# A change to a kernel

A Trainium2 kernel in raw Bass. Each change is traced through the code before it is run; then its result is given, and at the end why.

## The inputs

From the reference program:

~~~python
D_MODEL = 1024
BATCH = 1
SEQ = 256
DEPTH = 1
HEAD_DIM = 64
Q_BLOCK = 128
EPS = 1e-6
NEG = -1e30
FORCE_SCORE = 1e4
SB_HEADS = 8
SB_W = SB_HEADS * HEAD_DIM
NSA_HEADS = 8
NSA_GROUPS = 2
NSA_HPG = NSA_HEADS // NSA_GROUPS
NSA_W = NSA_HEADS * HEAD_DIM
NSA_KV_W = NSA_GROUPS * HEAD_DIM
CMP_LEN = 32
CMP_STRIDE = 16
SEL_BLOCK = 64
SEL_TOPN = 4
WINDOW = 256
HGRN_HEADS = 4
HGRN_DK = 128
HGRN_DV = 128
HGRN_K_W = HGRN_HEADS * HGRN_DK
HGRN_V_W = HGRN_HEADS * HGRN_DV
HGRN_CHUNK = 64
N_BRANCH = 3
IN_SPLITS = (SB_W, SB_W, SB_W, NSA_W, 6 * NSA_KV_W, 3 * NSA_HEADS, HGRN_K_W, HGRN_K_W, HGRN_V_W, HGRN_V_W, N_BRANCH * D_MODEL)
IN_WIDTH = sum(IN_SPLITS)
PEER_HEADS = 8
PEER_NKEYS = 128
PEER_EXPERTS = PEER_NKEYS * PEER_NKEYS
PEER_TOPK = 16
PEER_QDIM = 128
PEER_TOK_CHUNK = 128
DEPTH_2 = 2
N_A_LAYERS = DEPTH_2 // 2
N_B_LAYERS = DEPTH_2 - N_A_LAYERS
D_FF = 256 * ((8 * D_MODEL // 3 + 255) // 256)
CONV_WIDTH = 3
N_HEADS = D_MODEL // (2 * HEAD_DIM)
def setup_inputs(seed=0):
    out = dict(first_inputs(seed))
    for name, value in second_inputs(seed + 1).items():
        if name != "x":
            out[name + "_2"] = value
    return out
def setup_inputs(seed=0):
    import zlib
    import numpy as np
    out = dict(_drawn_inputs(seed))
    spreads = {}
    factors = {'norm_mix': 3.025,
     'norm_ffn': 15.169,
     'hgrn_norm': 6.316,
     'g_kv_2': 3.285,
     'g_subln_2': 50.901,
     'nsa_cmp_pe': 5.588}
    for name, (base, spread) in spreads.items():
        noise = np.random.default_rng([zlib.crc32(name.encode()), seed]).standard_normal(out[name].shape)
        drawn = base * np.exp(spread * noise) if base else spread * noise
        out[name] = jnp.asarray(drawn.astype(out[name].dtype))
    for name, factor in factors.items():
        out[name] = (out[name] * factor).astype(out[name].dtype)
    return out
~~~

## The kernel

This version passes the check below. Parts that the changes do not touch are left out, as marked.

~~~python
from contextlib import ExitStack
import concourse.bass as bass
import concourse.mybir as mybir
import numpy as np
F32, F32R = mybir.dt.float32, mybir.dt.float32r
U32 = mybir.dt.uint32
ALU = mybir.AluOpType
ACT = mybir.ActivationFunctionType
AX = mybir.AxisListType
P = 128
T, D = 256, 1024
TT = T // P
KD = D // P
HD = 64
# ... lines 15 to 17 left out
SB_W = HG_W = 512
PAIRS = SB_W // P
# ... lines 20 to 22 left out
CMP_LEN, CMP_STRIDE = 32, 16
N_CMP = T // CMP_STRIDE - 1
CPAD = N_CMP + 1
HG_HEADS = 4
# ... lines 27 to 30 left out
PANEL = 2048
PC = 256
SLOTS = 3
PE_HEADS, PE_K, PE_KEYS = 8, 16, 128
GROUP = 4
# ... lines 36 to 39 left out
DIFF_HEADS = 8
# ... lines 41 to 43 left out
def plan_panels():
    plan = []
    def add(name, count, pieces=1, words=PANEL, banks=(0, 1)):
# ... lines 47 to 64 left out
        add(name, 1, banks=())
# ... lines 66 to 75 left out
PLAN = plan_panels()
NP = len(PLAN)
FIRST = {}
for _p, _e in enumerate(PLAN):
    FIRST.setdefault(_e[0], _p)
BANK = [e[3] for e in PLAN]
WORDS = [e[2] for e in PLAN]
LANDED = [16 * sum(PLAN[q][1] for q in range(p % SLOTS, p + 1, SLOTS)) for p in range(NP)]
EVAC = [sum(b is not None for b in BANK[:p]) for p in range(NP + 1)]
# ... lines 85 to 93 left out
CMP_AT = KD * 12
GAIN.update(mix=P, peer=P + KD, kv=P + 2 * KD)
TAPS = P + 3 * KD
GAIN["diff"] = TAPS + CONV_W * KD
KEYS_AT = GAIN["diff"] + 1
assert CMP_AT + CMP_LEN == P
NORMS = [("mix", 2, 1 / D, 1.0), ("hg", 8, 1 / 128, 1.0), ("peer", 2, 1 / D, 1.0), ("final", 2, 1 / D, 1.0),
# ... lines 101 to 104 left out
NIDX = {n: k for k, (n, *_) in enumerate(NORMS)}
# ... lines 106 to 112 left out
MERGE_STEP = 6
PT_AT = T + TT * (T // CMP_STRIDE)
SMALL_LOADS = 8
def build(nc, io):
    ctx = ExitStack()
    with ctx:
        place = {}
        def sb(name, shape, dt=F32):
            place[name] = -(-nc.sbuf_base // 32) * 32
            return ctx.enter_context(nc.sbuf_tensor(name, shape, dt))
        def over(name, shape, at, skip=0):
            return nc.alloc_sbuf_tensor_at(name, shape, F32, offset=place[at] + skip)
        def sem(name):
            return ctx.enter_context(nc.semaphore(name))
# ... lines 127 to 130 left out
        xn = sb("xn", [P, TT, D])
        xh = sb("xh", [P, KD, T], F32R)
        xl = sb("xl", [P, KD, T], F32R)
# ... lines 134 to 138 left out
        cols = sb("cols", [P, KEYS_AT + PE_KEYS])
# ... lines 140 to 143 left out
        ss = sb("ss", [P, len(NORMS), 16])
        rstd = sb("rstd", [P, len(NORMS), 16])
        iota16 = sb("iota16", [P, PE_K])
        ARENA = 16968
        arena = sb("arena", [P, ARENA])
        top = [0]
        def carve(*shape, at=None, dt=None):
            n = int(np.prod(shape))
            a = top[0] if at is None else at
            top[0] = a + n
            assert top[0] <= ARENA, (top[0], ARENA)
            v = arena[:, a:a + n]
            if dt is not None:
                v = v.bitcast(dt)
            if len(shape) == 2:
                v = v.rearrange("p (a b) -> p a b", a=shape[0])
            if len(shape) == 3:
                v = v.rearrange("p (a b c) -> p a b c", a=shape[0], b=shape[1])
            return v
# ... lines 163 to 169 left out
        mixer_base = top[0]
# ... lines 171 to 177 left out
        n_q = carve(PAIRS, T)
        n_cmp = carve(2, T)
        gate_rows = carve(T)
        cmp_blk = [carve(2, CMP_LEN // 2, N_CMP) for _ in range(2)]
        vc_rows = carve(N_CMP)
        k_lev = carve(LEVELS, T, at=nsa_base)
        gm_base = top[0]
        top[0] = max(top[0], nsa_base + PAIRS * T + 3 * T + 4 * CMP_LEN // 2 * N_CMP + N_CMP)
        n_ksel, n_kwin, n_vsel, n_vwin = carve(T), carve(T), carve(TT, P), carve(TT, P)
        n_gate = carve(TT, N_GATES)
        kc, vc = carve(CPAD), carve(2, HD)
        gm = [carve(4, T, at=gm_base + 4 * T * half) for half in range(2)]
        hg_g, hg_k = carve(TT, HG_W), carve(HG_HEADS, T)
        top[0] = mixer_base
        n_sc = [carve(BW) for _ in range(4)]
        n_pt = [carve(3, P) for _ in range(4)]
        n_scc = carve(2, TT, CPAD)
        n_ptc = carve(2, TT, P)
        n_mx, n_sum, n_coef = carve(4, TT), carve(4, TT), carve(4, TT)
# ... lines 197 to 203 stand in the diff
        a_m = [xn[:, t, :].rearrange("p (l t) -> p l t", l=LEVELS) for t in range(TT)]
        m_t = carve(KD, T, at=mixer_base - CMP_LEN * HD)
        m_tmp = [carve(4, T, at=nsa_base + 4 * T * half) for half in range(2)]
        top[0] = 0
        late = [(FIRST["ffn0"] + j) % SLOTS for j in (1, 2)]
        home = [carve(ROW) for _ in range(6)]
        rows = [over(f"rows{j}", [P, ROW], "oh", 4 * ROW * j)[:, :] for j in range(3)]
        rows += home[1:] + home[:1]
        rows += [raw[s][:, :] for s in late]
        rows += [over(f"rows_{w}{s}", [P, ROW], f"{w}{s}")[:, :] for w in ("hi", "lo") for s in late]
        rows.append(over("rows_xh", [P, ROW], "xh")[:, :])
        EARLY = 2
        assert len(rows) == PE_K and place["ol"] == place["oh"] + 4 * 3 * PAIRS * T and place["al"] == place["ah"] + 4 * 2 * T
# ... lines 217 to 249 left out
        ACC = ctx.enter_context(nc.psum_tensor("acc", [P, 4, 512], F32))
        def bank(b):
            return PS[:, b, :] if b < 4 else ACC[:, b - 4, :]
# ... lines 253 to 261 left out
        evacuated = sem("evacuated")
        tables = sem("tables")
        cols_turned, cols_ready = sem("cols_turned"), sem("cols_ready")
        sumsq = [sem(f"sumsq{t}") for t in range(TT)]
        rstd_ready = [sem(f"rstd_ready{t}") for t in range(TT)]
        rows_ready = [sem(f"rows_ready{t}") for t in range(TT)]
# ... lines 268 to 280 left out
        n_blk, n_kc, n_kc_ready, vc_copied = sem("n_blk"), sem("n_kc"), sem("n_kc_ready"), sem("vc_copied")
        n_scored, n_max = sem("n_scored"), sem("n_max")
        n_scaled, n_coef_ready = [sem(f"n_scaled{a}") for a in range(2)], sem("n_coef_ready")
        n_exp, n_turned, n_pt_ready, n_out = sem("n_exp"), sem("n_turned"), sem("n_pt_ready"), sem("n_out")
        n_chain = sem("n_chain")
        c_scored, c_shift, c_exp, c_scaled = sem("c_scored"), sem("c_shift"), sem("c_exp"), sem("c_scaled")
        h_sig, h_silu, h_lev, h_chain = sem("h_sig"), sem("h_silu"), sem("h_lev"), sem("h_chain")
        h_scored, h_masked, h_cross, h_out, h_o_ready = sem("h_scored"), sem("h_masked"), sem("h_cross"), sem("h_out"), sem("h_o_ready")
        h_zero = sem("h_zero")
        m_added, m_mul = sem("m_added"), sem("m_mul")
        m_hi, m_lo = sem("m_hi"), sem("m_lo")
# ... lines 292 to 322 left out
        def _(sp):
# ... lines 324 to 350 left out
            for b, name in enumerate(("w_branch_sb", "w_branch_nsa", "w_branch_hgrn")):
# ... lines 352 to 354 left out
                for half in range(2):
# ... lines 356 to 358 left out
                    for a in range(2):
                        src = (w.rearrange("(a i d) n -> a d i n", a=2, d=HD) if b == 1 else
# ... lines 361 to 405 left out
        def _(pool):
# ... lines 407 to 419 left out
            def norm_tile(name, t):
# ... lines 421 to 424 left out
                pool.wait_ge(*{"hg": (hg_sq, TT * HG_HEADS), "diff": (df_sq, TT * DIFF_HEADS)}.get(name, (sumsq[t], SUMS[name])))
                g.tensor_scalar(m, m, scale / factor ** 2, EPS / factor ** 2, ALU.mult, ALU.add).then_inc(rstd_step, 1)
                rstd_steps[0] += 1
                pool.wait_ge(rstd_step, rstd_steps[0])
                g.tensor_tensor(rs, m, minus_half[:, c], ALU.pow).then_inc(rstd_ready[t], 1)
# ... lines 430 to 445 left out
            pat = [[P, TT], [-CMP_STRIDE, CPAD]]
            table(g.iota(dist_c, pat, base=1 - CMP_LEN, channel_multiplier=1, allow_small_or_imprecise_dtypes=True))
            select(dist_c, pat, 1 - CMP_LEN, 1, ALU.is_ge, FAR)
            table(g.memset(valid_c, 1.0))
            select(valid_c, pat, 1 - CMP_LEN, 1, ALU.is_ge, 0.0)
# ... lines 451 to 460 left out
            assert steps[0] == N_TABLES and sb_tables_done == SB_TABLES, (steps[0], sb_tables_done)
            g.memset(vc, 0.0).then_inc(n_kc_ready, 1)
            g.memset(kc, 0.0).then_inc(n_kc_ready, 1)
            g.dma_start(gb[:, 0:HG_W], io["hgrn_norm"].partition_broadcast(P).rearrange("p a n -> p (a n)")).then_inc(spread_loaded, 16)
            pool.wait_ge(n_kc, 1)
# ... lines 466 to 472 stand in the diff
                      "p0": io["g_norm_2"][0, 1:2], "pc": io["g_norm_2"][0, 3:4], "p1": io["g_norm_2"][0, 5:6],
                      "p2": io["g_norm_2"][1, 1:2], "pa": io["g_norm_2"][1, 3:4],
                      "p3": io["g_norm_2"][1, 5:6]}
            gain_free = {"peer": (h_silu, 4), "final": (gain_used, TT), "p0": (x_updated, X_AT["final"])}
            for k, (name, _) in enumerate(POSTS[1:]):
                gain_free[name] = (gain_used, TT * (k + 2))
            def load_gain(name):
                pool.wait_ge(*gain_free[name])
                src = spread[name]
                g.dma_start(gb[:, 0:src.shape[1]], src.partition_broadcast(P).rearrange("p a n -> p (a n)")).then_inc(spread_loaded, 16)
            load_gain("peer")
            norm("peer")
            def gather(n):
                pool.wait_ge(idx_ready, n + 1)
                for r in range(GROUPS):
# ... lines 488 to 491 left out
                    own = slice(r * GROUP, (r + 1) * GROUP)
                    g.tensor_copy(idx_now[:, own], pe_idx[:, bass.ds(n * PE_K + r * GROUP, GROUP)]).then_inc(idx_copied, 1)
# ... lines 494 to 522 left out
            pool.wait_ge(evacuated, EVAC[FIRST["o"]])
            def stage_diff(i):
                for b in range(2):
                    h = 2 * i + b
                    wait(pool, df_scored, 2 * h - 2)
                    for dst, src in ((df_qs, df_q), (df_ks, df_k)):
                        g.tensor_copy(dst[:, b, :], src[:, bass.ds(h, 1), :].rearrange("p a t -> p (a t)")).then_inc(df_staged, 1)
# ... lines 530 to 537 left out
        def _(act):
            def split(p, m=0, i=0):
                s = p % SLOTS
                act.wait_ge(raw_ready[s], along(LANDED, p, m, i))
                wait(act, panel_used, p + m * i - (SLOTS - 1))
                nc.scalar.activation(hi[s][:, 0:WORDS[p]], raw[s][:, 0:WORDS[p]], ACT.Copy).then_inc(hi_done, 1)
            def evac(p, out, func=ACT.Copy, scale=1.0, in_=None, m=0, i=0):
                act.wait_ge(panel_used, p + m * i + 1)
                nc.scalar.activation(out, bank(BANK[p]) if in_ is None else in_, func, scale=scale).then_inc(evacuated, 1)
# ... lines 547 to 555 left out
            for dst, src in small:
                act.dma_start(dst, src).then_inc(cols_loaded, 16)
            def norm_rows(name):
                k = NIDX[name]
                wait(act, turned, XBASE[name])
                nc.scalar.activation(xn[:, 0, :], x[:, 0, :], ACT.Square, accum_out=ss[:, k, 0:1]).then_inc(sumsq[0], 1)
                act.wait_ge(rstd_ready[1], k + 1)
                nc.scalar.activation(xn[:, 1, :], x[:, 1, :], ACT.Copy, scale=rstd[:, k, 1:2]).then_inc(rows_ready[1], 1)
            def turn(name, out, gain):
                for b in range((SEND[name] - SBASE[name]) // 2):
                    if name in XBASE:
                        act.wait_ge(turned, XBASE[name] + b + 1)
                    src = ACC[:, b, :].rearrange("p (k t) -> p k t", k=2)
                    if gain is None:
                        nc.scalar.activation(out[:, 2 * b:2 * b + 2, :], src, ACT.Copy).then_inc(turned_hi, 2)
                        continue
                    for j in range(2):
                        c = GAIN[gain] + (2 * b + j if gain != "diff" else 0)
# ... lines 574 to 586 stand in the diff
                return v[:, 2 * j:2 * j + 2, :].rearrange("p a t -> p (a t)")
            def token_bank(p):
                return bank(BANK[p]).rearrange("p (t n) -> p t n", t=TT)
            def step_sb(p):
                split(p + 2)
                j, kind = divmod(p, 3)
                if kind == 0:
                    evac(p, flat(sb_q, j), scale=HD ** -0.5)
                elif kind == 1:
                    evac(p, flat(sb_k, j))
                else:
                    evac(p, sb_v[:, :, j * PC:(j + 1) * PC], in_=token_bank(p))
            q0, c0, g0 = FIRST["nsa_q"], FIRST["nsa_kv"], FIRST["nsa_gate"]
            def step_nsa(p):
                split(p + 2)
                if p < c0:
                    evac(p, flat(n_q, p - q0), scale=HD ** -0.5)
                elif p == c0:
                    evac(p, n_cmp.rearrange("p a t -> p (a t)"))
                else:
# ... lines 607 to 610 left out
                    nc.scalar.activation(v_, b[:, T:2 * T].rearrange("p (t n) -> p t n", t=TT), ACT.Copy).then_inc(evacuated, 1)
            def step(p):
                step_sb(p) if p < q0 else step_nsa(p)
            def sb_pair(i):
                for a in range(2):
# ... lines 616 to 618 left out
                    nc.scalar.activation(sb_u[a], z, ACT.Sigmoid, scale=-1.0).then_inc(sb_sig, 1)
                    nc.scalar.activation(sb_p[a], z, ACT.Sigmoid).then_inc(sb_sig, 1)
                step(3 + 2 * i)
                for a in range(2):
                    act.wait_ge(sb_turned, 2 * i + a + 1)
                    wait(act, sb_out, 2 * i + a - 1)
                    nc.scalar.activation(sb_pt[a].rearrange("p a b -> p (a b)"), bank(6 + a)[:, 0:3 * P], ACT.Copy).then_inc(sb_pt_ready, 1)
                step(4 + 2 * i)
                act.wait_ge(sb_out, 2 * i + 2)
                nc.scalar.activation(oh[:, 0, i:i + 1, :], bank(3)[:, 0:T].rearrange("p (a t) -> p a t", a=1), ACT.Copy).then_inc(o_hi, 1)
# ... lines 629 to 635 left out
            nc.scalar.activation(n_gate, bank(BANK[g0])[:, T:T + TT * N_GATES].rearrange("p (t n) -> p t n", t=TT), ACT.Copy).then_inc(gate_ready, 1)
            def nsa_exp(h, a):
                for br in range(2):
                    u = 2 * br + a
                    act.wait_ge(n_max, 2 * h + br + 1)
                    for t in range(TT):
                        nc.scalar.activation(n_sc[u][:, KEYS[t]], n_sc[u][:, KEYS[t]], ACT.Exp, bias=n_mx[:, u, t:t + 1],
                                             accum_out=n_sum[:, u, t:t + 1]).then_inc(n_exp, 1)
# ... lines 644 to 646 left out
            def nsa_turned(h, a):
                wait(act, n_out, h - 1)
                act.wait_ge(n_turned, 3 * h + 1)
                nc.scalar.activation(n_pt[a].rearrange("p a b -> p (a b)"), bank(0)[:, 0:3 * P], ACT.Copy).then_inc(n_pt_ready, 1)
                act.wait_ge(n_turned, 3 * h + 2)
                nc.scalar.activation(n_pt[2 + a][:, 0:2].rearrange("p a b -> p (a b)"), bank(2)[:, T:2 * T], ACT.Copy).then_inc(n_pt_ready, 1)
                act.wait_ge(n_turned, 3 * h + 3)
                nc.scalar.activation(n_pt[2 + a][:, 2], bank(3)[:, PT_AT:PT_AT + P], ACT.Copy).then_inc(n_pt_ready, 1)
                nc.scalar.activation(n_ptc[0:CPAD, a].rearrange("p t s -> p (t s)"), bank(3)[0:CPAD, 0:TT * P], ACT.Copy).then_inc(n_pt_ready, 1)
            def nsa_out(i):
                act.wait_ge(n_out, 2 * i + 2)
                nc.scalar.activation(oh[:, 1, i:i + 1, :], bank(2)[:, 0:T].rearrange("p (a t) -> p a t", a=1), ACT.Copy).then_inc(o_hi, 1)
            h0, m0 = FIRST["hg"], FIRST["merge"]
            def evac_hg(p):
                j, kind = divmod(p - h0, 4)
                if kind < 2:
                    evac(p, flat((hg_q, hg_f)[kind], j))
                else:
                    evac(p, (hg_i, hg_g)[kind - 2][:, :, j * PC:(j + 1) * PC], in_=token_bank(p))
            def gate_evac(p):
                b, j = divmod(p - m0, MERGE_STEP)
                wait(act, m_mul, 2 * (b - 1) + j // 2 + 1)
                evac(p, flat(gm[j // 2], j % 2), func=ACT.Sigmoid)
# ... lines 670 to 673 left out
            nc.scalar.activation(kc[:, 0:N_CMP], bank(2)[:, 0:N_CMP], ACT.Copy)
            nc.scalar.activation(vc_rows, bank(3)[:, 0:N_CMP], ACT.Copy).then_inc(vc_copied, 1)
            split(h0 + 2)
            evac_hg(h0)
            act.wait_ge(n_kc, 2)
            nc.scalar.activation(vc[0:N_CMP, :, :], bank(2)[0:N_CMP, T:T + P].rearrange("p (g d) -> p g d", g=2), ACT.Copy).then_inc(n_kc_ready, 1)
            def nsa_pair(i):
                act.wait_ge(n_coef_ready, i + 1)
                for br in range(2):
                    for t in range(TT):
                        nc.scalar.activation(n_sc[2 * br][:, KEYS[t]], n_sc[2 * br][:, KEYS[t]], ACT.Copy, scale=n_coef[:, 2 * br, t:t + 1])\
                            .then_inc(n_scaled[0], 1)
                for a in range(2):
                    nsa_exp_cmp(2 * i + a, a)
# ... lines 688 to 713 stand in the diff
                act.wait_ge(h_scored, i + 1)
                wait(act, h_out, i)
                nc.scalar.activation(a_x, bank(3)[:, 0:P], ACT.Copy).then_inc(h_cross, 1)
                if i % 2:
# ... lines 718 to 723 stand in the diff
                                         accum_out=ss[:, NIDX["hg"], i + t * HG_HEADS:i + t * HG_HEADS + 1]).then_inc(hg_sq, 1)
# ... lines 725 to 731 stand in the diff
                split(p + 2)
                if BANK[p] is not None:
# ... lines 734 to 742 stand in the diff
            norm_rows("peer")
            turn("peer", xh, "peer")
            def best_exp(n):
                act.wait_ge(best_ready, n + 1)
                nc.scalar.activation(pe_exp[:, bass.ds(n * PE_K, PE_K)], pe_best, ACT.Exp, bias=pe_nb,
                                     accum_out=pe_sum[:, bass.ds(n, 1)]).then_inc(exp_done, 1)
            p0 = FIRST["peer_q"]
            for j in range(4):
# ... lines 751 to 756 left out
                own = slice(j % 2 * 2 * P, (j % 2 + 1) * 2 * P)
                for a in range(2):
                    nc.scalar.activation(pe_sc[:, a, 2 * j:2 * j + 2, :].rearrange("p h k -> p (h k)"), ACC[:, 2 * a + j // 2, own],
                                         ACT.Copy).then_inc(pe_sc_ready, 1)
            def weights(n):
                for r in range(GROUPS):
                    own = slice(r * GROUP, (r + 1) * GROUP)
                    act.wait_ge(u_used, PE_K * n + GROUP * (r + 1))
                    nc.scalar.activation(pe_gelu[:, own], pe_h[:, own], ACT.Gelu).then_inc(gelu_done, 1)
                    act.wait_ge(act_ready, GROUPS * n + r + 1)
                    for k in range(r * GROUP, (r + 1) * GROUP):
                        wait(act, v_used, PE_K * n + k + 1 - DIAGS)
                        nc.scalar.activation(diag[:, k % DIAGS, :], ident[:, :], ACT.Copy, scale=pe_act[:, k:k + 1]).then_inc(diag_ready, 1)
# ... lines 770 to 777 left out
            def ffn(f):
                p0 = FIRST[f"ffn{f}"]
                last = p0 + 3 * FF_STEPS - 1
                def silu(p, m=0, r=0):
                    act.wait_ge(panel_used, p + m * r + 1)
                    act.wait_ge(evacuated, along(EVAC, p, m, r))
                    nc.scalar.activation(ff_s.rearrange("p f t -> p (f t)"), bank(BANK[p]), ACT.Silu).then_inc(evacuated, 1)
                def upper(p, down_done, m=0, r=0, out=ah[:, :, :]):
                    act.wait_ge(evacuated, along(EVAC, p, m, r) + 2)
                    act.wait_ge(panel_used, down_done)
                    nc.scalar.activation(out, ff_a, ACT.Copy).then_inc(ff_hi, 1)
# ... lines 789 to 805 left out
            def post(name, panels):
                k, after = NIDX[name], dict(POSTS)[name]
                for t in range(TT):
                    act.wait_ge(*((branch_half, [n for n, _ in POSTS].index(name) + 1) if t == 0 else (panel_used, panels)))
                    act.wait_ge(sumsq[1 - t], SUMS[name] - 1 + t)
                    nc.scalar.activation(sq_dump, ACC[:, 2 * t:2 * t + 2, :].rearrange("p b n -> p (b n)"), ACT.Square,
                                         accum_out=ss[:, k, t:t + 1]).then_inc(sumsq[t], 1)
# ... lines 813 to 816 left out
                act.wait_ge(sumsq[1], SUMS[after] - 1)
                nc.scalar.activation(sq_dump, x[:, 0, :], ACT.Square, accum_out=ss[:, k, 0:1]).then_inc(sumsq[0], 1)
                act.wait_ge(rstd_ready[0], k + 1)
                nc.scalar.activation(xn[:, 0, :], x[:, 0, :], ACT.Copy, scale=rstd[:, k, 0:1]).then_inc(rows_ready[0], 1)
# ... lines 821 to 826 left out
            def conv(j):
# ... lines 828 to 833 left out
                nc.scalar.activation(yh[:, bass.ds(2 * j, 2), :], cv_z, ACT.Copy).then_inc(cv_hi, 1)
# ... lines 835 to 858 left out
            def diff_exp(h, b):
                for c in range(2):
                    u = 2 * b + c
                    act.wait_ge(df_max, 2 * h + c + 1)
                    for t in range(TT):
                        nc.scalar.activation(df_sc[u][:, KEYS[t]], df_sc[u][:, KEYS[t]], ACT.Exp, bias=df_mx[:, u, t:t + 1],
                                             accum_out=df_sum[:, u, t:t + 1]).then_inc(df_exp, 1)
            def diff_turned(h, b):
                act.wait_ge(df_turned, h + 1)
                wait(act, df_out, h - 1)
                nc.scalar.activation(df_pt[b].rearrange("p n t -> p (n t)"), bank(b)[:, 0:3 * P], ACT.Copy).then_inc(df_pt_ready, 1)
            def diff_out(h, b):
                act.wait_ge(df_out, h + 1)
                for t in range(TT):
                    wait(act, df_sq, TT * (h - 2) + t + 1)
                    nc.scalar.activation(sq_dump[:, (TT * b + t) * P:(TT * b + t + 1) * P], bank(2 + b)[:, t * P:(t + 1) * P], ACT.Square,
                                         accum_out=ss[:, NIDX["diff"], bass.ds(h + t * DIFF_HEADS, 1)]).then_inc(df_sq, 1)
                nc.scalar.activation(df_o[:, :, bass.ds(h * P, P)], bank(2 + b)[:, 0:TT * P].rearrange("p (t e) -> p t e", t=TT),
                                     ACT.Copy).then_inc(df_o_ready, 1)
# ... lines 878 to 895 left out
        def _(dve):
# ... lines 897 to 902 left out
            def split(p, m=0, i=0):
                s = p % SLOTS
                dve.wait_ge(hi_done, p + m * i + 1)
                v.tensor_tensor(lo[s][:, 0:WORDS[p]], raw[s][:, 0:WORDS[p]], hi[s][:, 0:WORDS[p]].bitcast(F32), ALU.subtract).then_inc(lo_done, 1)
            def square(rows, dump, out):
                return v.scalar_tensor_tensor(out=dump, in0=rows, scalar=1.0, in1=rows, op0=ALU.mult, op1=ALU.mult, accum_out=out)
            def norm_rows(name):
                k = NIDX[name]
                wait(dve, turned, XBASE[name])
                square(x[:, 1, :], xn[:, 1, :], ss[:, k, 1:2]).then_inc(sumsq[1], 1)
                dve.wait_ge(rstd_ready[0], k + 1)
                v.tensor_scalar(xn[:, 0, :], x[:, 0, :], rstd[:, k, 0:1], None, ALU.mult).then_inc(rows_ready[0], 1)
            def turn(name, out_hi, out_lo, gain):
                for b in range((SEND[name] - SBASE[name]) // 2):
                    dve.wait_ge(turned_hi, SBASE[name] + 2 * b + 2)
                    src = ACC[:, b, :].rearrange("p (k t) -> p k t", k=2)
                    for j in range(2):
                        c = GAIN[gain] + (2 * b + j if gain != "diff" else 0) if gain else 0
                        s = cols[:, c:c + 1] if gain else 1.0
# ... lines 922 to 935 stand in the diff
                    for t in range(TT):
                        n = (t + 1) * P
                        v.tensor_tensor_scan(out=sb_e[a][t][:, 1:n + 1], data0=sb_u[a][:, KEYS[t]][:, ::-1], data1=zeros[:, 0:n], initial=1.0,
                                             op0=ALU.mult, op1=ALU.add).then_inc(sb_scan, 1)
                    dve.wait_ge(sb_scan, 4 * i + 2 * a + 2)
                    dve.wait_ge(sb_sig, 4 * i + 2 * a + 2)
                    wait(dve, sb_turned, 2 * i + a - 1)
# ... lines 943 to 948 stand in the diff
                v.tensor_tensor(ol[:, 0, i:i + 1, :], bank(3)[:, 0:T].rearrange("p (a t) -> p a t", a=1),
                                oh[:, 0, i:i + 1, :].bitcast(F32), ALU.subtract).then_inc(o_lo, 1)
            for i in range(PAIRS):
                sb_pair(i)
            SCORE_LINKS, SCALE_LINKS = 6, 4
# ... lines 954 to 958 left out
            def nsa_scores(h, i, a):
                wait(dve, n_turned, 3 * h - 3)
                slope = slopes[:, i + 4 * a:i + 4 * a + 1]
                for br in range(2):
                    u = 2 * br + a
                    dve.wait_ge(n_scored, 2 * h + br + 1)
                    then(v.scalar_tensor_tensor(out=n_sc[u], in0=dist.rearrange("p n s -> p (n s)"),
                                                scalar=slope, in1=bank(4 + 2 * a + br)[:, 0:BW], op0=ALU.mult, op1=ALU.add))
# ... lines 967 to 969 left out
            def nsa_scores_cmp(h, i, a):
                slope = slopes[:, i + 4 * a:i + 4 * a + 1]
                dve.wait_ge(c_scored, i + 1)
                wait(dve, n_turned, 6 * i)
# ... lines 974 to 976 left out
                v.tensor_tensor(n_scc[:, a], n_scc[:, a], c_mx[:, a, :].unsqueeze(2).to_broadcast([P, TT, CPAD]), ALU.subtract).then_inc(c_shift, 1)
            def nsa_scale(i):
# ... lines 979 to 991 left out
                then(v.tensor_reduce(c_sum, n_scc, AX.X, ALU.add))
                then(v.reciprocal(c_sum, c_sum))
                v.tensor_tensor(c_sum, c_sum, gates[:, 3 * i:3 * i + 1].rearrange("p r a t -> p (r a) t"), ALU.mult)
                then(v.tensor_tensor(n_scc, n_scc, valid_c.unsqueeze(1).to_broadcast([P, 2, TT, CPAD]), ALU.mult))
                v.tensor_tensor(n_scc, n_scc, c_sum.unsqueeze(3).to_broadcast([P, 2, TT, CPAD]), ALU.mult).then_inc(c_scaled, 1)
            def nsa_out(i):
# ... lines 998 to 1014 stand in the diff
                nsa_scores(a, 0, a)
            split(h0 + 1)
            split(h0 + 2)
            dve.wait_ge(gate_ready, 1)
            def hg_silu():
                dve.wait_ge(h_sig, 1)
                v.tensor_tensor(hg_q, hg_q, hg_k, ALU.mult).then_inc(h_silu, 1)
                dve.wait_ge(h_sig, 2)
                dve.wait_ge(h_silu, 1)
                v.tensor_scalar(hg_k, hg_f, -1.0, 1.0, ALU.mult, ALU.add).then_inc(h_silu, 1)
            def hg_gate():
                dve.wait_ge(h_sig, 3)
                dve.wait_ge(spread_loaded, 16)
                v.tensor_tensor(hg_g, hg_g, hg_o, ALU.mult).then_inc(h_silu, 1)
                dve.wait_ge(h_silu, 3)
                v.tensor_tensor(hg_g, hg_g, gb[:, 0:HG_W].unsqueeze(1).to_broadcast([P, TT, HG_W]), ALU.mult).then_inc(h_silu, 1)
            for i in range(PAIRS):
                nsa_scale(i)
                p = h0 + 1 + 2 * i
                if i + 1 < PAIRS:
                    for a in range(2):
                        nsa_scores(2 * i + 2 + a, i + 1, a)
                    split(p + 2)
                    split(p + 3)
                else:
# ... lines 1040 to 1049 stand in the diff
                def then(ins, n=1):
                    ins.then_inc(h_chain, 1)
                    done[0] += 1
                def sync():
                    dve.wait_ge(h_chain, c + done[0])
                q, f, k, s = (w[:, i, :] for w in (hg_q, hg_f, hg_k, hg_s))
# ... lines 1056 to 1058 left out
                for l in range(1, LEVELS + 1):
                    h = 2 ** (l - 1)
                    half = lambda w, r: w.rearrange("p (b r h) -> p b r h", r=2, h=h)[:, :, r, :]
                    if l < LEVELS:
                        qo, ko = half(q_lev[:, l, :], 1), half(k_lev[:, l, :], 0)
                    else:
                        qo, ko = q_x.unsqueeze(1), k_x.unsqueeze(1)
                    v.tensor_tensor(ko, half(k, 0), half(s, 0), ALU.mult).then_inc(h_lev, 1)
                    if l > 1:
                        sync()
                    v.tensor_tensor(qo, half(q, 1), half(f, 1), ALU.mult).then_inc(h_lev, 1)
                    if l == LEVELS:
                        break
                    n = T // (2 * h)
                    left = half(f, 0)[:, :, h - 1:h].to_broadcast([P, n, h])
                    right = half(f, 1)[:, :, h - 1:h].to_broadcast([P, n, h])
                    dve.wait_ge(h_lev, 18 * i + 2 * l + 1)
                    then(v.tensor_tensor(half(s, 0), half(s, 0), right, ALU.mult))
# ... lines 1077 to 1093 stand in the diff
                link(v.tensor_tensor(hg_o[:, t, :], hg_o[:, t, :], hg_g[:, t, :], ALU.mult))
            for t in range(TT):
                own = slice(t * HG_HEADS, (t + 1) * HG_HEADS)
# ... lines 1097 to 1106 stand in the diff
                                      ACC[:, 2 * half:2 * half + 2, :], ALU.mult)
                ins.then_inc(m_mul, 1)
                if b:
                    dve.wait_ge(m_mul, u + 1)
                    v.tensor_tensor(own, own, m_tmp[half], ALU.add).then_inc(m_added, 1)
                else:
                    dve.wait_ge(m_mul, u + 1)
            for p in range(m0 + 4, FIRST["w_out"]):
                if p > m0 + 4:
                    split(p + 2)
# ... lines 1117 to 1128 stand in the diff
                dve.wait_ge(panel_used, p + 1)
                xc = x[:, :, j * PC:(j + 1) * PC]
                v.tensor_tensor(xc, xc, bank(BANK[p]).rearrange("p (t n) -> p t n", t=TT), ALU.add).then_inc(evacuated, 1)
            dve.wait_ge(evacuated, EVAC[FIRST["peer_q"]])
            norm_rows("peer")
            turn("peer", xh, xl, "peer")
            dve.wait_ge(turned, XEND["peer"])
            dve.wait_ge(spread_loaded, 16 * 2)
            for t in range(TT):
                dve.wait_ge(rows_ready[t], XIDX["peer"] + 1)
                v.tensor_tensor(xn[:, t, :], xn[:, t, :], gb[:, :], ALU.mult).then_inc(gain_used, 1)
# ... lines 1140 to 1186 left out
            def best_index(n):
# ... lines 1188 to 1203 left out
                v.scalar_tensor_tensor(out=pe_idx[:, bass.ds(n * PE_K, PE_K)], in0=pe_e[:, 0, :], scalar=float(PE_KEYS), in1=pe_e[:, 1, :],
                                       op0=ALU.mult, op1=ALU.add).then_inc(idx_ready, 1)
# ... lines 1206 to 1215 left out
            def dots(n, t, r):
                for k in range(r * GROUP, (r + 1) * GROUP):
                    dve.wait_ge(row_landed[k], 16 * (n + 1))
                    v.scalar_tensor_tensor(out=rows[k][:, 0:D], in0=rows[k][:, 0:D], scalar=1.0, in1=xn[:, t, :], op0=ALU.mult, op1=ALU.mult,
                                           accum_out=pe_h[:, k:k + 1]).then_inc(u_used, 1)
            def weigh(n, r):
                own = slice(r * GROUP, (r + 1) * GROUP)
# ... lines 1223 to 1417 left out
            for t in range(TT):
                own = slice(t * DIFF_HEADS, (t + 1) * DIFF_HEADS)
# ... lines 1420 to 1429 left out
        def _(pe):
# ... lines 1431 to 1451 left out
            def token_tile(p, t, out, c=slice(0, PC), lh=xh, ll=xl, ks=range(KD)):
                wh, wl = views(p, KD)
                r = slice(t * P, (t + 1) * P)
                for k in ks:
                    last = exact3(out, lh[:, k, r], ll[:, k, r], wh[:, k, c], wl[:, k, c], k == 0, k == KD - 1)
                return last
# ... lines 1458 to 1484 left out
            h0, m0 = FIRST["hg"], FIRST["merge"]
            def by_token(p):
                return p in (2, 5) or (h0 <= p < m0 and (p - h0) % 4 >= 2)
            def fill(p, parts=(0, 1)):
# ... lines 1489 to 1492 left out
                for part in parts:
                    own = slice(part * T, (part + 1) * T)
# ... lines 1495 to 1564 left out
            for g in range(2):
                if g:
                    pe.wait_ge(evacuated, EVAC[h0])
# ... lines 1568 to 1579 left out
            nc.tensor.transpose(bank(2)[0:N_CMP, T:T + P], vc_rows, ident[:, :]).then_inc(n_kc, 1)
            pe.wait_ge(n_kc_ready, 3)
            nsa_cmp_scores(0)
            def nsa_turn(h, i, a):
                wait(pe, n_pt_ready, 4 * h)
                wait(pe, o_lo, PAIRS + i)
                pe.wait_ge(c_scaled, i + 1)
                for br in range(2):
# ... lines 1588 to 1591 left out
                    last.then_inc(n_turned, 1)
                for t in range(TT):
                    last = nc.tensor.transpose(bank(3)[0:CPAD, t * P:(t + 1) * P], n_scc[:, a, t, :], ident[:, :])
                last.then_inc(n_turned, 1)
            def nsa_sum(h, i, a):
# ... lines 1597 to 1605 left out
                last.then_inc(n_out, 1)
# ... lines 1607 to 1620 left out
            def hg_head(i):
                if i == 0:
                    pe.wait_ge(o_lo, 2 * PAIRS)
# ... lines 1624 to 1640 left out
            for i in range(HG_HEADS):
                hg_head(i)
            def branch(p):
                b, half = (p - m0) // MERGE_STEP, (p - m0) % MERGE_STEP - 4
                begin(p)
                wait(pe, m_mul, 2 * (b - 1) + half + 1)
                for f in range(4):
                    last = feature_tile(p, f, ACC[:, 2 * half + f // 2, (f % 2) * T:(f % 2 + 1) * T], PAIRS, oh[:, b], ol[:, b])
                last.then_inc(panel_used, 1)
            for p in range(m0 + 4, FIRST["w_out"]):
                if BANK[p] is not None:
                    fill(p)
                else:
                    if p == m0 + 2 * MERGE_STEP + 4:
                        pe.wait_ge(turned_lo, SEND["hg"])
                    branch(p)
                if p == m0 + 2 * MERGE_STEP - 1:
                    pe.wait_ge(m_mul, 3)
# ... lines 1659 to 1667 stand in the diff
            turn("peer", xn)
            def peer_scores(out, t, heads):
                for h in heads:
                    for a in range(2):
                        r = slice(a * HD, (a + 1) * HD)
                        last = mm(out[:, 2 * a + h // 4, (h % 4) * P:(h % 4 + 1) * P], pe_q[r, h, t * P:(t + 1) * P], cols[r, KEYS_AT:KEYS_AT + PE_KEYS], True, True)
                last.then_inc(pe_scored, 1)
            def first_scores(j):
                pe.wait_ge(evacuated, EVAC[FIRST["peer_q"]] + j + 1)
                wait(pe, pe_sc_ready, 2 * j)
                peer_scores(ACC, 0, (2 * j, 2 * j + 1))
# ... lines 1679 to 1727 left out
            def project(name, lh, ll, late=None):
                for j in range(4):
                    p = FIRST[name] + j
                    begin(p)
                    own = slice((j % 2) * PC, (j % 2 + 1) * PC)
# ... lines 1733 to 1747 left out
            for t in range(TT):
                pe.wait_ge(rows_ready[t], XIDX["f0"] + 1)
# ... lines 1750 to 1821 left out
~~~

## The check

Each version is built for the chip and then run in the instruction-level simulator with its race detector on. The run must end, and the outputs must be finite and agree with the reference within bounds. A version can fail by a data race, a semaphore race, a deadlock, NaN or inf, wrong values, a read of memory that it has not written, or a refusal by the build. The simulator fills memory that was never written with NaN and refuses most reads of bytes that still belong to an earlier tile.

## Change 1, to the kernel above

~~~diff
--- before.py
+++ after.py
@@ -197,7 +197,7 @@
         c_mx, c_sum = carve(2, TT), carve(2, TT)
         hg_q, hg_f, hg_i = carve(HG_HEADS, T), carve(HG_HEADS, T), carve(TT, HG_W)
         assert top[0] <= nsa_base
-        hg_o, hg_s = carve(TT, HG_W, at=mixer_base), carve(HG_HEADS, T)
+        hg_s, hg_o = carve(HG_HEADS, T, at=mixer_base), carve(TT, HG_W)
         q_x, k_x, a_x = carve(P), carve(P), carve(P)
         hg_dump = carve(TT, P)
         q_lev = carve(LEVELS, T, at=mixer_base - CMP_LEN * HD)
@@ -466,7 +466,7 @@
             g.memset(q_lev, 0.0).then_inc(h_zero, 1)
             pool.wait_ge(c_scored, PAIRS)
             g.memset(k_lev, 0.0).then_inc(h_zero, 1)
-            pool.wait_ge(n_out, 2 * PAIRS)
+            pool.wait_ge(n_turned, 6 * PAIRS)
             g.memset(hg_s, 1.0).then_inc(h_zero, 1)
             norm("hg")
             spread = {"hg": io["hgrn_norm"], "peer": io["norm_ffn"], "final": io["norm_final"].unsqueeze(0),
@@ -574,13 +574,13 @@
                         nc.scalar.activation(out[:, 2 * b + j, :], src[:, j, :], ACT.Copy, scale=cols[:, c:c + 1])\
                             .then_inc(turned_hi, 1)
             act.wait_ge(x_loaded, 16)
-            norm_rows("mix")
+            nc.scalar.activation(xn[:, 0, :], x[:, 0, :], ACT.Square, accum_out=ss[:, NIDX["mix"], 0:1]).then_inc(sumsq[0], 1)
             split(0)
-            split(1)
             act.wait_ge(cols_turned, 1)
             nc.scalar.activation(cols[:, :], bank(3)[:, 0:KEYS_AT + PE_KEYS], ACT.Copy).then_inc(cols_ready, 1)
             act.wait_ge(cols_ready, 1)
             turn("mix", xh, "mix")
+            split(1)
             for w, name in ((wcmp_k, "nsa_w_cmp_k"), (wcmp_v, "nsa_w_cmp_v")):
                 act.dma_start(w, io[name][0].rearrange("(l p) j -> p l j", p=P)).then_inc(wcmp_loaded, 16)
             def flat(v, j):
@@ -688,26 +688,24 @@
                 more = i + 1 < PAIRS
                 p = h0 + 1 + 2 * i
                 split(p + 2)
+                evac_hg(p)
+                nsa_turned(2 * i, 0)
                 if more:
                     nsa_exp(2 * i + 2, 0)
-                evac_hg(p)
-                if not more:
+                else:
                     nc.scalar.activation(hg_k.rearrange("p h t -> p (h t)"), hg_q.rearrange("p h t -> p (h t)"), ACT.Sigmoid).then_inc(h_sig, 1)
-                nsa_turned(2 * i, 0)
+                nsa_turned(2 * i + 1, 1)
                 if more:
+                    evac_hg(p + 1)
                     nsa_exp(2 * i + 3, 1)
+                    split(p + 3)
+                    nsa_out(i)
                 else:
                     nc.scalar.activation(hg_f.rearrange("p h t -> p (h t)"), hg_f.rearrange("p h t -> p (h t)"), ACT.Sigmoid).then_inc(h_sig, 1)
-                nsa_turned(2 * i + 1, 1)
-                if more:
                     split(p + 3)
-                    evac_hg(p + 1)
-                    nsa_out(i)
-                else:
-                    split(p + 3)
-                    nc.scalar.activation(hg_o.rearrange("p t w -> p (t w)"), hg_g.rearrange("p t w -> p (t w)"), ACT.Sigmoid).then_inc(h_sig, 1)
                     nsa_out(i)
                     gate_evac(m0)
+                    nc.scalar.activation(hg_o.rearrange("p t w -> p (t w)"), hg_g.rearrange("p t w -> p (t w)"), ACT.Sigmoid).then_inc(h_sig, 1)
             for i in range(PAIRS):
                 nsa_pair(i)
             def hg_head(i):
@@ -718,6 +716,8 @@
                     split(m0 + 4 + i // 2)
                     gate_evac(m0 + 2 + i // 2)
                 act.wait_ge(h_out, i + 1)
+                if i == 0:
+                    act.wait_ge(h_silu, 4)
                 for t in range(TT):
                     wait(act, hg_sq, TT * i - 1 + t)
                     nc.scalar.activation(hg_dump[:, t, :], bank(2)[:, t * P:(t + 1) * P], ACT.Square,
@@ -725,7 +725,6 @@
                 nc.scalar.activation(hg_o[:, :, i * P:(i + 1) * P], bank(2)[:, 0:2 * P].rearrange("p (t v) -> p t v", t=TT), ACT.Copy).then_inc(h_o_ready, 1)
             split(m0 + 3)
             gate_evac(m0 + 1)
-            act.wait_ge(h_silu, 4)
             for i in range(HG_HEADS):
                 hg_head(i)
             for p in range(m0 + 4, FIRST["w_out"]):
@@ -734,9 +733,9 @@
                     gate_evac(p)
                 if p == m0 + 2 * MERGE_STEP - 1:
                     turn("hg", oh[:, 2, :, :], None)
-            for half in range(2):
-                act.wait_ge(m_added, 3 + half)
-                nc.scalar.activation(xh[:, 4 * half:4 * half + 4, :], m_t[:, 4 * half:4 * half + 4, :], ACT.Copy).then_inc(m_hi, 1)
+            for n, f in enumerate((slice(0, 4), slice(4, 6), slice(6, 8))):
+                act.wait_ge(m_added, 3 + n)
+                nc.scalar.activation(xh[:, f, :], m_t[:, f, :], ACT.Copy).then_inc(m_hi, 1)
             for j in range(4):
                 split(FIRST["w_out"] + j + 2)
             act.wait_ge(evacuated, EVAC[FIRST["peer_q"]])
@@ -922,14 +921,30 @@
                         v.scalar_tensor_tensor(out=out_lo[:, 2 * b + j, :], in0=src[:, j, :], scalar=s,
                                                in1=out_hi[:, 2 * b + j, :].bitcast(F32), op0=ALU.mult, op1=ALU.subtract).then_inc(turned_lo, 1)
             dve.wait_ge(x_loaded, 16)
-            norm_rows("mix")
+            k = NIDX["mix"]
+            square(x[:, 1, :], xn[:, 1, :], ss[:, k, 1:2]).then_inc(sumsq[1], 1)
+            for t in range(TT):
+                dve.wait_ge(rstd_ready[t], k + 1)
+                v.tensor_scalar(xn[:, t, :], x[:, t, :], rstd[:, k, t:t + 1], None, ALU.mult).then_inc(rows_ready[t], 1)
             split(0)
-            split(1)
             dve.wait_ge(cols_ready, 1)
             turn("mix", xh, xl, "mix")
-            for p in range(2, 5):
+            for p in range(1, 5):
                 split(p)
             dve.wait_ge(tables, SB_TABLES)
+            def compressed():
+                dve.wait_ge(evacuated, EVAC[FIRST["nsa_kv"] + 1])
+                half = CMP_STRIDE // 2
+                for g in range(2):
+                    own = slice(g * HD, (g + 1) * HD)
+                    for w in range(2):
+                        src = n_cmp[own, w, :].rearrange("p (n l q) -> p q l n", l=half, q=2)
+                        emb = cols[own, CMP_AT:CMP_AT + CMP_LEN].rearrange("p (l q) -> p q l", q=2)
+                        for q in range(2):
+                            for j in range(2):
+                                l = slice(j * half, (j + 1) * half)
+                                v.tensor_tensor(cmp_blk[g][q * HD:(q + 1) * HD, w, l, :], src[:, q, :, j:j + N_CMP],
+                                                emb[:, q, l].unsqueeze(2).to_broadcast([HD, half, N_CMP]), ALU.add).then_inc(n_blk, 1)
             def sb_pair(i):
                 for a in range(2):
                     dve.wait_ge(sb_sig, 4 * i + 2 * a + 1)
@@ -943,6 +958,8 @@
                     for t in range(TT):
                         last = v.tensor_tensor(sb_a[a][:, KEYS[t]], sb_p[a][:, KEYS[t]], sb_e[a][t][:, (t + 1) * P - 1::-1], ALU.mult)
                     last.then_inc(sb_attn, 1)
+                if i == PAIRS - 1:
+                    compressed()
                 for p in (5 + 2 * i, 6 + 2 * i):
                     split(p)
                 dve.wait_ge(o_hi, i + 1)
@@ -998,17 +1015,6 @@
                 dve.wait_ge(o_hi, PAIRS + i + 1)
                 v.tensor_tensor(ol[:, 1, i:i + 1, :], bank(2)[:, 0:T].rearrange("p (a t) -> p a t", a=1),
                                 oh[:, 1, i:i + 1, :].bitcast(F32), ALU.subtract).then_inc(o_lo, 1)
-            half = CMP_STRIDE // 2
-            for g in range(2):
-                own = slice(g * HD, (g + 1) * HD)
-                for w in range(2):
-                    src = n_cmp[own, w, :].rearrange("p (n l q) -> p q l n", l=half, q=2)
-                    emb = cols[own, CMP_AT:CMP_AT + CMP_LEN].rearrange("p (l q) -> p q l", q=2)
-                    for q in range(2):
-                        for j in range(2):
-                            l = slice(j * half, (j + 1) * half)
-                            v.tensor_tensor(cmp_blk[g][q * HD:(q + 1) * HD, w, l, :], src[:, q, :, j:j + N_CMP],
-                                            emb[:, q, l].unsqueeze(2).to_broadcast([HD, half, N_CMP]), ALU.add).then_inc(n_blk, 1)
             h0, m0 = FIRST["hg"], FIRST["merge"]
             dve.wait_ge(tables, N_TABLES)
             for a in range(2):
@@ -1040,10 +1046,10 @@
                     split(p + 2)
                     hg_silu()
                     split(p + 3)
-                    hg_gate()
-                nsa_out(i)
-            split(m0 + 3)
+                if i + 1 < PAIRS:
+                    nsa_out(i)
             dve.wait_ge(h_zero, 3)
+            dve.wait_ge(h_silu, 2)
             def hg_head(i):
                 c = 14 * i
                 done = [0]
@@ -1077,17 +1083,22 @@
                     dve.wait_ge(h_lev, 18 * i + 2 * l + 2)
                     sync()
                     then(v.tensor_tensor(half(f, 1), half(f, 1), left, ALU.mult))
-                if i % 2:
-                    split(m0 + 4 + i // 2)
+                if i == 0:
+                    nsa_out(PAIRS - 1)
+                    split(m0 + 3)
+                    hg_gate()
                 for t in range(TT):
                     dve.wait_ge(h_scored, i + 1)
                     wait(dve, h_out, i)
                     v.tensor_tensor(a_m[t], ACC[:, 2 * t:2 * t + 2, :].rearrange("p b (l t) -> p (b l) t", t=P), level_mask, ALU.mult).then_inc(h_masked, 1)
+                if i % 2:
+                    split(m0 + 4 + i // 2)
             for i in range(HG_HEADS):
                 hg_head(i)
             split(m0 + 6)
             k = NIDX["hg"]
             heads = lambda w: w.rearrange("p t (h d) -> p (t h) d", d=P)
+            dve.wait_ge(h_silu, 4)
             dve.wait_ge(h_o_ready, HG_HEADS)
             dve.wait_ge(h_out, HG_HEADS)
             for t in range(TT):
@@ -1097,10 +1108,24 @@
                 dve.wait_ge(rstd_ready[t], k + 1)
                 v.tensor_tensor(heads(hg_o)[:, own], heads(hg_o)[:, own], rstd[:, k, own].unsqueeze(2).to_broadcast([P, HG_HEADS, P]), ALU.mult)\
                     .then_inc(rows_ready[t], 1)
+            def merged_low(f, n):
+                dve.wait_ge(m_hi, n)
+                v.tensor_tensor(xl[:, f, :], m_t[:, f, :], xh[:, f, :].bitcast(F32), ALU.subtract).then_inc(m_lo, 1)
             def merged(u):
                 b, half = divmod(u, 2)
                 dve.wait_ge(panel_used, m0 + MERGE_STEP * b + 4 + half + 1)
                 wait(dve, m_added, u - 3)
+                if u == 5:
+                    for j in range(2):
+                        f = slice(4 + 2 * j, 6 + 2 * j)
+                        v.tensor_tensor(m_tmp[1][:, 2 * j:2 * j + 2].rearrange("p f t -> p (f t)"), gm[1][:, 2 * j:2 * j + 2].rearrange("p f t -> p (f t)"),
+                                        ACC[:, 2 + j, :], ALU.mult).then_inc(m_mul, 1)
+                        if j:
+                            merged_low(slice(4, 6), 2)
+                        dve.wait_ge(m_mul, u + 1 + j)
+                        v.tensor_tensor(m_t[:, f, :], m_t[:, f, :], m_tmp[1][:, 2 * j:2 * j + 2], ALU.add).then_inc(m_added, 1)
+                    merged_low(slice(6, 8), 3)
+                    return
                 own = m_t[:, 4 * half:4 * half + 4, :]
                 out = m_tmp[half] if b else own
                 ins = v.tensor_tensor(out.rearrange("p (b f) t -> p b (f t)", b=2), gm[half].rearrange("p (b f) t -> p b (f t)", b=2),
@@ -1117,12 +1142,10 @@
                 b, j = divmod(p - m0, MERGE_STEP)
                 if j >= 4:
                     merged(2 * b + j - 4)
+                if p == m0 + 2 * MERGE_STEP + 4:
+                    merged_low(slice(0, 4), 1)
                 if p == m0 + 2 * MERGE_STEP - 1:
                     turn("hg", oh[:, 2, :, :], ol[:, 2, :, :], None)
-            for half in range(2):
-                f = slice(4 * half, 4 * half + 4)
-                dve.wait_ge(m_hi, half + 1)
-                v.tensor_tensor(xl[:, f, :], m_t[:, f, :], xh[:, f, :].bitcast(F32), ALU.subtract).then_inc(m_lo, 1)
             for j in range(4):
                 p = FIRST["w_out"] + j
                 split(p + 2)
@@ -1659,9 +1682,9 @@
                     turn("hg", hg_o)
             p = FIRST["w_out"]
             begin(p)
-            for half in range(2):
-                pe.wait_ge(m_lo, half + 1)
-                token_tile(p, 0, bank(BANK[p])[:, 0:PC], ks=range(4 * half, 4 * half + 4))
+            for n, ks in enumerate((range(0, 4), range(4, 6), range(6, 8))):
+                pe.wait_ge(m_lo, n + 1)
+                token_tile(p, 0, bank(BANK[p])[:, 0:PC], ks=ks)
             token_tile(p, 1, bank(BANK[p])[:, PC:2 * PC]).then_inc(panel_used, 1)
             for j in range(1, 4):
                 panel_b(p + j)
~~~

### Trace

1. Inventory, in diff order.
 - Carve: `hg_s` moves to `mixer_base`; `hg_o` follows it; `q_x, k_x, a_x` come after.
 - Pool: the wait before `memset(hg_s)` changes from `n_out` 8 to `n_turned` 24.
 - ACT start: `norm_rows("mix")` shrinks to one Square; `split(1)` moves behind `turn`.
 - ACT `nsa_pair`: reordered; the sigmoid into `hg_o` goes after `nsa_out`.
 - ACT `hg_head`: the `h_silu` 4 wait moves into head 0, after `h_out`.
 - ACT merge: three `m_hi` pieces.
 - DVE start: both row scalings go to DVE; `split(1)` is later.
 - DVE: `compressed()` runs in the last `sb_pair`.
 - DVE tail of NSA: `nsa_out(3)`, `split(m0+3)` and `hg_gate` move into `hg_head(0)` after the level loop; an `h_silu` 2 wait is added.
 - DVE merge: `merged(5)` in two parts, with `merged_low`. PE: three `m_lo` waits.

2. Addresses, in words from `mixer_base`. `KEYS[t]` is (t+1)·128 wide, so `BW` is 384. `n_sc` takes 0–1536. `n_pt[0]` is 1536–1920, `n_pt[1]` 1920–2304, `n_pt[2]` 2304–2688, `n_pt[3]` 2688–3072. In the new layout `hg_s` is 0–1024, `hg_o` 1024–2048, `q_x` 2048–2176, `k_x` 2176–2304, `a_x` 2304–2432, `hg_dump` 2432–2688. So `q_x` and `k_x` did not move, and both lie inside `n_pt[1]`.

3. Is the earlier memset of `hg_s` safe? Of the NSA buffers, its 0–1024 lies over `n_sc[0]` to `n_sc[2]` only. PE reads `n_sc` in the transposes of `nsa_turn`, which give three `n_turned` each; eight heads give 24 = `6 * PAIRS`. The Trainium skill's tensor engine page says matmuls complete in program order, and a transpose is one. The scores' other users precede the transposes. `pool.wait_ge(n_turned, 6 * PAIRS)` closes it for these bytes.

4. Is the sigmoid into `hg_o` safe? 1024–2048 covers `n_pt[0]` and the start of `n_pt[1]`, which PE reads in `nsa_sum`. ACT issues it after `nsa_out(3)`, which holds `act.wait_ge(n_out, 2 * i + 2)` = 8. All sums are done, so it is ordered.

5. Which waits left DVE ahead of `hg_head(0)`? Before, `h_zero` 3 implied `n_out` 8 through Pool, and `nsa_out(3)` implied it again through `o_hi` 8. Now `h_zero` 3 implies only `n_turned` 24, and `nsa_out(3)` stands after the level loop. Among the remaining waits are `nsa_out(2)`, giving `o_hi` 7 and so `n_out` 6; `h_sig` 1 and 2; `h_silu` 2; and `hi_done` for panels h0+9 and h0+10.

6. Does `h_sig` 2 cover head 7's sum? ACT issues that sigmoid after `nsa_turned(7, 1)`, whose `wait(act, n_out, h - 1)` asks 6. So the writes of `n_pt[1]` by ACT precede it, but ACT asks for `n_out` 8 only afterwards, in `nsa_out(3)`. `hi_done` of h0+10 comes from `split(p + 3)`, also ahead of `nsa_out(3)`, and needs `panel_used` h0+8, the fill of panel h0+7. ACT already evacuated that panel in `evac_hg(p)`, before `nsa_turned(6, 0)`; it says nothing of the sum of head 7.

7. What does head 0 write in the loop? `LEVELS` is 8, because `xn`'s 1024 words split into (l t) with t = 128. At l = 1 the targets are `q_lev` and `k_lev`. At a middle trip, l = 4, they are again those, with waits on `h_lev` 9 and 10 and `h_chain`, all incremented by DVE itself. At l = 8 `qo, ko = q_x.unsqueeze(1), k_x.unsqueeze(1)`, and both `tensor_tensor` instructions write 2048–2304, before `if i == 0: nsa_out(PAIRS - 1)`.

8. PE reads those bytes in `nsa_sum` of head 7 (a = 1): ACT fills `n_pt[a]` for it with `n_pt_ready`, and the sum ends with `n_out` 8. The body of `nsa_sum` is left out, yet this copy has that consumer. DVE holds `n_out` 6 and `n_turned` 24, both reachable with the sum pending. The write is unordered with the read. Seven levels of DVE work make actual overlap unlikely in time, but no semaphore makes the order. Three lines ahead of the loop are left out; the printed counts of `h_lev` (18 per head, 16 in the loop) put two increments there. No wait on `n_out` is shown.

9. Do other tenants have the same trouble? `a_x` and `hg_dump` lie in `n_pt[2]` and are written by ACT, after its `n_out` 8 wait in `nsa_out(3)`. Those are ordered.

10. Could head 0's new order deadlock? DVE `nsa_out(3)` waits `o_hi` 8, which ACT gives from PE's sums; neither needs head 0's levels. PE's `o_lo` 8 follows. `hg_gate` waits `h_sig` 3, after `gate_evac(m0)`; panel m0's splits were issued earlier. ACT waits `h_silu` 4 after `h_out` 1, and DVE gives 4 before the masks that PE needs. No cycle appears in the printed lines.

11. Mix norm: `rows_ready[0]` and `[1]` still get one increment each. DVE overwrites the dump in `xn[:, 0]` after `rstd_ready[0]`, which Pool gives after `sumsq[0]`. `hi_done` keeps panel order 0, 1, 2, so moving `split(1)` only delays panel 1.

12. `compressed()`: panels 6 and 7 are `nsa_q` and 8 is `c0`, so `EVAC[9]` needs panel 8's evacuation, which is `step(4 + 2 * i)` at i = 2, before pair 3. `n_cmp` is written by then, and `cols` was ready long before. The `sb_` carves are left out, so their overlap with `cmp_blk` is not decidable here.

13. Merge: `m_added` reaches 3 at u = 4, then 4 and 5 in u = 5, matching ACT's `3 + n`. `m_mul` reaches 6 and 7, matching `u + 1 + j`. `m_lo` runs 1, 2, 3 over slices 0:4, 4:6, 6:8, as PE waits. Gate panels through m0+15 precede `panel_used` m0+17, so `xh` and `xl` are free of those reads. Each `ACC[:, 2 + j, :]` product is 512 wide on both sides.

14. Weighing: the counts and reorderings agree. The first fault is DVE's level-8 write of `q_x`/`k_x` over `n_pt[1]` while PE's sum for head 7 may still read it. The missing order holds on every schedule, although the values would probably survive. The forecast is a data race, with the unseen lines before the loop as the main reservation.

Verdict before the run: it fails with a data race (chance of passing: 17 in 100).

### Result

The version failed with a data race.

~~~text
RaceCondition: Single-core race (core 0)
WRITE(arena) without proper synchronization with prior op READ(arena) which is PE instruction #1380, but this WRITE is only synchronized with PE instructions through #1342.
Prior Instruction I-6724 :  PE Matmult out=[dt.float32@ps_set+132224:[[2048, 64], [1, 128]]] in=[dt.float32@arena_set+6080:[[16968, 128], [1, 128]], dt.float32@arena_set+14291:[[16968, 128], [1, 64]]] start_tensor_calc=False stop_tensor_calc=False tile_size=(128, 64) tile_position=(0, 64) 
Current Instruction I-2968 : DVE TensorTensor out=[dt.float32@arena_set+6080:[[16968, 128], [1, 128]]] in=[dt.float32@arena_set+15940:[[16968, 128], [1, 128]], dt.float32@arena_set+3904:[[16968, 128], [1, 128]]] op=AluOpType.mult  update:S[h_lev]++1
~~~

## Trying a fix

Steps 7 and 8 found it: arena word 6080 is `k_x`, inside `n_pt[1]`, written by DVE while synchronized only through PE #1342, before #1380. `q_x` shares the slip. A repair supplies `n_out` 8 before head 0's first level-8 write, leaving seven levels of overlap.

~~~diff
--- before.py
+++ after.py
@@ -1070,4 +1070,6 @@
                     else:
                         qo, ko = q_x.unsqueeze(1), k_x.unsqueeze(1)
+                        if i == 0:
+                            dve.wait_ge(n_out, 2 * PAIRS)
                     v.tensor_tensor(ko, half(k, 0), half(s, 0), ALU.mult).then_inc(h_lev, 1)
                     if l > 1:
~~~

`n_out` 8 follows the last sum, so both level-8 writes then come after every PE read of `n_pt[1]`. No count or address changes. The sums need neither head 0's levels nor DVE's `nsa_out(3)`, so a new cycle is unlikely. The main risk is a later race or wrong value in the reordered head or the split merge that this first stop hid; the printed counts there agree. Chance of passing: 80 in 100.

The patched version passed the check.

The run confirms that the added wait removes the race and that no other fault shows in the simulator; the patched version was not run on a chip. The patch cures the fault. It gives up the overlap of head 0's level-8 writes with NSA's last sum, but keeps levels 1 to 7 ahead of `nsa_out(PAIRS - 1)`. The same wait ahead of the level loop would also order the bytes, at the cost of the whole overlap.

## Why change 1 failed

In the passing kernel the same order came from Pool's `n_out` 8 wait before `h_zero` 3, and again from `nsa_out(3)` ahead of `hg_head(0)`. A wait for transposes does not cover sums that PE issues after them.

The deciding rule is on the Trainium skill's architecture page: engines run in parallel, and unsynced access to the same memory is a real hazard. A chip could therefore compute head 7 from overwritten weights; that the overlap occurs in time is not run.

The trace in hindsight. Steps 5 to 8 decided it, and they hold. Recounted: 2048–2304 for `q_x` and `k_x`, 24 turns, `o_hi` 7 giving `n_out` 6, `hi_done` through h0+10 needing `panel_used` h0+8, 18 `h_lev` per head, `m_mul` 7, `m_added` 5.

Step 8 leaned on the unseen body of `nsa_sum`, and both it and step 14 on the unseen lines before the loop; the message settles both. "the values would probably survive" remains a guess, not run. No second fault was named, and the patched version, which keeps all the other moves, passed; the `sb_` overlap left open in step 12 drew no objection there.

To carry over. When a wait is weakened or moved later, list every buffer read or written by the code that the old wait covered and the new one does not, including ones that did not move. Check that the remaining waits cover the other engines' earlier reads and writes that conflict with each access.
